# A change to a kernel

A Trainium2 kernel in raw Bass. Each change is traced through the code before it is run; then its result is given, and at the end why.

## The inputs

From the reference program:

~~~python
D_MODEL = 1024
BATCH = 1
SEQ = 256
DEPTH = 2
GRID_W = 64
CTX_LEN = 256
HEAD_DIM = 64
MIX_WIDTH = D_MODEL
RET_WIDTH = MIX_WIDTH // 4
SSD_WIDTH = MIX_WIDTH // 2
NA_WIDTH = MIX_WIDTH - RET_WIDTH - SSD_WIDTH
RET_HEADS = RET_WIDTH // HEAD_DIM
RET_DK = HEAD_DIM
SSD_HEADS = SSD_WIDTH // HEAD_DIM
SSD_HEADDIM = HEAD_DIM
SSD_GROUPS = 2
SSD_STATE = 64
SSD_CONV = 3
NA_HEADS = NA_WIDTH // HEAD_DIM
NA_WIN_ROWS = 8
NA_WIN_COLS = 16
NA_QBLOCK_COLS = 16
NA_KEY_COLS = NA_QBLOCK_COLS + NA_WIN_COLS
SCAN_CHUNK = 128
N_EXPERTS = 16
N_GROUPS = 4
EXPERTS_PER_GROUP = N_EXPERTS // N_GROUPS
TOP_K = 2
D_EXPERT = D_MODEL // 2
ROPE_BASE = 10000.0
EPS = 1e-6
IN_COLS = 4 * RET_WIDTH + 2 * SSD_WIDTH + 2 * SSD_GROUPS * SSD_STATE + 2 * SSD_HEADS + 3 * NA_WIDTH
SSD_XBC = SSD_WIDTH + 2 * SSD_GROUPS * SSD_STATE
SSD_XB = SSD_WIDTH + SSD_GROUPS * SSD_STATE
kernel_name = "hybrid_prefix_retention_ssd_natten_moe"
~~~

The reference program's inputs, by name, type and shape:

~~~text
x: float32 [1, 256, 1024]
c: float32 [1, 1024]
ctx: float32 [1, 256, 1024]
c_ctx: float32 [1024]
w_mod: float32 [2, 1024, 6144]
b_mod: float32 [2, 6144]
norm_mix: float32 [2, 1024]
norm_ffn: float32 [2, 1024]
w_in: float32 [2, 1024, 3088]
w_out: float32 [2, 1024, 1024]
ret_decay_f: float32 [2, 4]
ret_decay_b: float32 [2, 4]
ssd_conv_w: float32 [2, 3, 768]
ssd_conv_b: float32 [2, 768]
ssd_dt_bias_f: float32 [2, 8]
ssd_dt_bias_b: float32 [2, 8]
ssd_a_log_f: float32 [2, 8]
ssd_a_log_b: float32 [2, 8]
ssd_d: float32 [2, 8]
ssd_norm: float32 [2, 512]
na_q_norm: float32 [2, 64]
na_k_norm: float32 [2, 64]
na_rpb: float32 [2, 4, 15, 31]
router_w: float32 [1024, 16]
router_b: float32 [16]
w_gate: float32 [2, 16, 1024, 512]
w_up: float32 [2, 16, 1024, 512]
w_down: float32 [2, 16, 512, 1024]
~~~

## The kernel

This version passes the check below. Parts that the changes do not touch are left out, as marked.

~~~python
from contextlib import ExitStack
import math
import numpy as np
import concourse.bass as bass
from concourse import mybir
F32 = mybir.dt.float32
U32 = mybir.dt.uint32
I32 = mybir.dt.int32
ALU = mybir.AluOpType
ACT = mybir.ActivationFunctionType
AX = mybir.AxisListType
P = 128
D = 1024
KD = D // P
DEPTH = 2
GRID = 64
CTX = 256
SEQ = 256
TOK = CTX + SEQ
NT = TOK // P
HD = 64
RET_H, SSD_H, NA_H = 4, 8, 4
NH = SSD_H + RET_H
STATE = 64
NE = 16
# ... lines 26 to 29 left out
IN_PIECES = (("bc_dt", 2048, 272), ("x", 1536, 512), ("ret_qk", 0, 512), ("ret_vg", 512, 512),
             ("z", 1024, 512), ("na_qk", 2320, 512), ("na_v", 2832, 256))
CAP = P
# ... lines 33 to 39 stand in the diff
C_COS = C_MASK + 64
C_SIN = C_COS + 128
# ... lines 42 to 46 left out
L_BMOD, L_NMIX, L_NFFN, L_CW, L_CB = 0, 48, 56, 64, 82
N_COLP = 88
R_DTB, R_DEC, R_D, R_NQK, R_NORM = 0, 16, 40, 48, 560
N_ROWP = 1072
def shape_constants():
# ... lines 52 to 64 left out
    first = np.clip(q - 8, 0, GRID - 16)
    c[:, C_MASK:C_MASK + GRID] = np.where((k >= first) & (k < first + 16), 0.0, NEG)
    inv = (1.0 / (10000.0 ** (np.arange(16, dtype=np.float32) / 16))).astype(np.float32)
    for n in range(2):
        t = np.arange(P) + n * P
        for axis, pos in enumerate((t // GRID, t % GRID)):
            ang = pos[:, None].astype(np.float32) * inv
            for half in range(2):
                at = n * 64 + axis * 32 + half * 16
# ... lines 74 to 81 left out
def trunk(nc, ins, out):
    x, ctx_in = ins["x"], ins["ctx"]
    es = ExitStack()
    with es:
        sems = {}
        def S(name):
            if name not in sems:
                sems[name] = es.enter_context(nc.semaphore(name))
            return sems[name]
        def per_layer(name, l):
            T = len(tiles(l))
# ... lines 93 to 106 stand in the diff
            table.update(dict.fromkeys(("mf_dve", "mb_pool", "diag_pe"), 2 * T))
# ... lines 108 to 114 stand in the diff
        def upto(name, l, n):
            return n + sum(per_layer(name, m) for m in range(l))
        def sb(name, *shape):
            return es.enter_context(nc.sbuf_tensor(name, [P, *shape], F32))
        h = sb("h", NT, D)
        featT = sb("featT", KD, TOK)
# ... lines 121 to 131 stand in the diff
        stat2 = sb("stat2", 64)
        pw = sb("pw", 64)
# ... lines 134 to 140 stand in the diff
            n = int(np.prod(shape))
            at = cursor[0]
            cursor[0] += n
            assert cursor[0] <= ARENA
# ... lines 145 to 153 left out
        XV = carve(NT, NH * HD)
        at = cursor[0]
# ... lines 156 to 160 left out
        BCT = carve(2, TOK)
        Bt = carve(NT, P)
        retT = carve(4, TOK)
        naT = carve(4, TOK)
        at = cursor[0]
# ... lines 166 to 169 left out
        at = cursor[0]
        Hs = carve(2, NT, 384)
# ... lines 172 to 174 left out
        y2 = carve(NH, HD)
# ... lines 176 to 180 left out
        Mret = carve(RET_H, P)
# ... lines 182 to 186 left out
        at = cursor[0]
        cursor[0] = at_gate
        diag = carve(2, D)
# ... lines 190 to 192 left out
        at = cursor[0]
        dx = carve(SSD_H, HD)
        cursor[0] = at
        PT = carve(2, 4, P)
        bias = carve(NA_H, 6, GRID)
# ... lines 198 to 203 left out
        EX = carve(288)
# ... lines 205 to 212 left out
        slots = [ring[:, 0, :], ring[:, 1, :]] + [carve(SLOT) for _ in range(4)]
# ... lines 214 to 230 left out
        place = carve(NT, NE)
# ... lines 232 to 241 left out
        gathered = [Xg[:, 0, :], diag[:, 0, :]]
        back = gathered + [Yb[:, 0, :], Yb[:, 1, :]]
        ps = es.enter_context(nc.psum_tensor("ps", [P, 8, 512], F32))
        ident = const[:, C_ID:C_ID + P]
# ... lines 246 to 251 stand in the diff
            return ap.rearrange("p (g c) -> p g c", g=2)[:, :, 0:4 * n]
# ... lines 253 to 261 left out
        def spread(ap, n):
            return ap.unsqueeze(2).to_broadcast([P, ap.shape[1], n])
        def repeat(ap, n):
            return ap.unsqueeze(1).to_broadcast([P, n, ap.shape[1]])
        def tiles(l):
            return list(range(NT)) if l < DEPTH - 1 else [2, 3]
        def in_jobs(l):
            jobs = [("bc_dt", "f", 4, "A"), ("bc_dt", "f", 5, "A"), ("bc_dt", "dt", 0, "D")]
            jobs += [("x", "f", f, "A") for f in range(4)]
            jobs += [("ret_qk", "t", t, "D") for t in range(NT)]
            jobs += [("ret_vg", "t", t, "A") for t in range(NT)]
            jobs += [("z", "t", t, "A") for t in tiles(l)]
            jobs += [("na_qk", "t", t, "D") for t in range(NT)]
            jobs += [("na_v", "t", t, "D") for t in range(NT)]
            return jobs
# ... lines 277 to 283 left out
        STATE_STEPS = ((0, 0), (1, 1), (0, 1), (1, 0), (0, 2), (1, 3))
# ... lines 285 to 287 left out
        def att_units(l):
            return [(t, hd) for t in tiles(l) for hd in range(NA_H)]
        def segs(l):
            return [0, 1] if l < DEPTH - 1 else [1]
        def dve_jobs_done(l, name, i):
# ... lines 293 to 309 stand in the diff
            return r * NE + (i * 2 + c)
        def load_rounds(eng, l):
            eng.wait_ge(S("rounds_dve"), upto("rounds_dve", l, 1))
            first = 0
            for m in range(l):
                first = first + eng.value_load(rounds[0:1, m:m + 1], min_val=1, max_val=len(tiles(m)))
            return first, eng.value_load(rounds[0:1, l:l + 1], min_val=1, max_val=len(tiles(l)))
        rows_in = [nc.dram_tensor(f"ffn_rows{l}", (P * len(tiles(l)), D), F32, kind="Internal").ap() for l in range(DEPTH)]
        rows_out = [nc.dram_tensor(f"expert_rows{l}", (NO_ROW + 1, D), F32, kind="Internal").ap() for l in range(DEPTH)]
        block = es.enter_context(nc.Block())
        @block.sync
        def _(sp):
            sp.dma_start(const[:, :], ins["consts"]).then_inc(S("ld_const"), 16)
            sp.dma_start(condT[:, :, :], ins["condT"]).then_inc(S("ld_cond"), 16)
            sp.dma_start(h[:, 0:2, :], ctx_in.rearrange("(t p) d -> p t d", p=P)).then_inc(S("ld_h0"), 16)
            sp.dma_start(h[:, 2:4, :], x.rearrange("(t p) d -> p t d", p=P)).then_inc(S("ld_h1"), 16)
# ... lines 326 to 346 stand in the diff
                for half, dr0 in ((0, 5), (1, 4)):
                    for hd in range(NA_H):
                        base = ((l * NA_H + hd) * 15 + dr0) * 31 + 15 - (GRID - 1)
                        sp.dma_start(bias[64 * half:64 * half + 64, hd, :, :],
# ... lines 351 to 365 stand in the diff
                    k = 8 if j < 2 else 4
# ... lines 367 to 374 stand in the diff
                for c, j in ((0, 2), (1, 0), (1, 1), (1, 2)):
                    load_expert(c, c, j)
                sp.wait_ge(S("turn_act"), upto("turn_act", l, KD))
                sp.dma_start(rows_in[l].rearrange("(t p) d -> p t d", p=P), tokA[:, tiles(l)[0]:NT, :]
                             ).then_inc(S("f_stored"), 16)
                sp.wait_ge(S("zero_pool"), 1)
                sp.dma_start(rows_out[l][NO_ROW:NO_ROW + 1, :].rearrange("o (p c) -> (o p) c", p=P), zero8[:, :]
                             ).then_inc(X("no_row", l), 16)
                first, R = load_rounds(sp, l)
# ... lines 384 to 390 left out
            sp.wait_ge(S("h_end"), upto("h_end", DEPTH - 1, 2))
            for l in range(DEPTH):
                sp.wait_ge(X("no_row", l), 16)
            sp.dma_start(out.rearrange("(t p) d -> p t d", p=P), h[:, 2:4, :]).then_inc(S("stored"), 16)
            sp.wait_ge(S("stored"), 16)
        @block.tensor
        def _(pe):
# ... lines 398 to 417 stand in the diff
                    pe.wait_ge(S("mod_evac"), upto("mod_evac", l, 1))
                for k in range(KD):
                    if k >= 4:
                        pe.wait_ge(S(which + "_evac"), upto(which + "_evac", l, k - 3))
                    for j, t in enumerate(ts):
                        i = tr(ps[:, 1 + k % 4, P * t:P * t + P], tokA[:, t, P * k:P * k + P], ident)
                    i.then_inc(S(which + "_tr"), 1)
            def project(l):
                jobs = in_jobs(l)
                pe.wait_ge(S("a_evac"), upto("a_evac", l, KD))
# ... lines 428 to 436 stand in the diff
                        if d:
                            pe.wait_ge(S("in_dve"), upto("in_dve", l, d))
                    bank = ps[:, n % 4, :]
                    if kind == "f":
# ... lines 441 to 456 left out
            def turn_operands(l):
                jobs = in_jobs(l)
# ... lines 459 to 492 left out
            def states(l):
                pe.wait_ge(S("x_evac"), upto("x_evac", l, 5))
                pe.wait_ge(S("ret_evac"), upto("ret_evac", l, NT))
                for n, (d, t) in enumerate(STATE_STEPS):
# ... lines 497 to 499 left out
                    bank = ps[:, 3 + n % 2, :]
                    for g in range(2):
                        mm(bank[64 * g:64 * g + 64, 0:256], Bt[:, t, 64 * g:64 * g + 64],
                           VW[:, 6 * g:6 * g + 4, :], start=True, stop=True)
                    for r in range(RET_H):
                        i = mm(bank[64 * (r % 2):64 * (r % 2) + 64, 256 + 64 * (r // 2):320 + 64 * (r // 2)],
# ... lines 506 to 511 stand in the diff
                if n > 0:
# ... lines 513 to 515 left out
                for hf in range(2):
# ... lines 517 to 522 stand in the diff
                    s = slice(64 * g, 64 * g + 64)
                    mm(ps[:, 6 + g, 0:P], BCT[s, 0, c], BCT[s, 1, c], start=True, stop=True)
                for r in range(RET_H):
                    s = slice(64 * (r % 2), 64 * (r % 2) + 64)
                    o = P * (1 + r // 2)
                    i = mm(ps[:, 6 + r % 2, o:o + P], retT[s, 2 + r // 2, c], retT[s, r // 2, c],
                           start=True, stop=True)
                i.then_inc(S("sc_pe"), 1)
# ... lines 531 to 561 stand in the diff
                mm(ps[:, 6, :], GT, rf[:, 0:4, :], start=True, stop=False)
                mm(ps[:, 6, :], LT, rbk[:, 0:4, :], start=False, stop=True).then_inc(S("seg_pe"), 1)
                states(l)
                for n, t in enumerate(tiles(l)):
                    scan_tile(l, n, t)
            def attention(l):
                un = att_units(l)
                pe.wait_ge(S("comb_dve"), upto("comb_dve", l, len(tiles(l))))
                def scores(n):
                    t, hd = un[n]
# ... lines 572 to 583 left out
                def turn(n):
                    t, hd = un[n]
# ... lines 586 to 592 left out
                def values(n):
                    t, hd = un[n]
                    nk = NT if t >= 2 else 2
                    pe.wait_ge(S("pt_dve"), upto("pt_dve", l, n + 1))
                    tile = n // NA_H
# ... lines 598 to 604 stand in the diff
                scores(0)
                for n in range(N):
                    if n + 1 < N:
# ... lines 608 to 615 stand in the diff
                for k in range(KD):
                    if k >= 2:
                        pe.wait_ge(S("mixT"), upto("mixT", l, k - 1))
                    for t in ts:
                        i = tr(ps[:, 6 + k % 2, P * t:P * t + P], tokA[:, t, P * k:P * k + P], ident)
# ... lines 621 to 630 stand in the diff
                        for k in range(KD):
                            i = mm(ps[:, 4 + n % 2, :], featT[:, k, P * t:P * t + P], piece(p)[:, k, :],
                                   start=k == 0, stop=k == KD - 1)
                        i.then_inc(S("out_pe"), 1)
                        n += 1
            def gate_rows(l, which):
                pe.wait_ge(S(f"diag{which}"), upto(f"diag{which}", l, len(segs(l))))
# ... lines 638 to 661 left out
            def places(l):
                ts = tiles(l)
                pe.wait_ge(S("chosen_dve"), upto("chosen_dve", l, 1))
                of = lambda t: chosen[:, 4 * (t - ts[0]):4 * (t - ts[0]) + 4, :]
                for t in ts:
                    for u in range(ts[0], t + 1):
                        mm(ps[:, 1, NE * t:NE * t + NE], ONE if u < t else LT, of(u), start=u == ts[0], stop=u == t)
                for t in ts:
                    i = mm(ps[:, 2, 0:NE], ONE, of(t), start=t == ts[0], stop=t == ts[-1])
                i.then_inc(S("pos_pe"), 1)
            def experts(l):
# ... lines 673 to 707 left out
                def down(r, i, c):
# ... lines 709 to 712 left out
                    W = slots[3 * c + 2].rearrange("p (k c) -> p k c", k=4)
# ... lines 714 to 728 left out
                with pe.Fori(0, R) as n_round:
# ... lines 730 to 734 left out
                    pair(r, 0, False)
# ... lines 736 to 743 stand in the diff
                decay_sums(l)
# ... lines 745 to 754 left out
        def _(act):
            A = nc.scalar.activation
            chain = [0]
            def link(ins):
                chain[0] += 1
                ins.then_inc(S("act_chain"), 1)
# ... lines 761 to 766 stand in the diff
            def norm_evac(l, which, ts):
                m = 0 if which == "a" else 1
                act.wait_ge(S("modA"), upto("modA", l, 1))
                for k in range(0, KD):
                    act.wait_ge(S(which + "_tr"), upto(which + "_tr", l, k + 1))
# ... lines 772 to 778 stand in the diff
                nconv = 0
                act.wait_ge(S("pad_zero"), upto("pad_zero", l, 1))
                for n, (name, kind, i, eng) in enumerate(jobs):
                    if eng != "A":
                        continue
                    act.wait_ge(S("in_pe"), upto("in_pe", l, n + 1))
                    bank = ps[:, n % 4, :]
# ... lines 786 to 798 left out
                for n, f in enumerate((4, 5, 0, 1, 2, 3)):
                    act.wait_ge(S("conv_dve"), upto("conv_dve", l, n + 1))
                    dst = xT[:, f, :] if f < 4 else BCT[:, f - 4, :]
# ... lines 802 to 811 left out
            def turn_operands(l):
                for n, f in enumerate((4, 0, 1, 2, 3)):
                    act.wait_ge(S("x_tr"), upto("x_tr", l, n + 1))
                    src = heads(ps[:, 4 + n % 2, :], NT)
                    c = P * f + P * (f // 2)
                    dst = Bt[:, :, :] if f == 4 else XV[:, :, c:c + P]
# ... lines 818 to 828 left out
            def softplus(l):
                act.wait_ge(S("ld_rowp"), upto("ld_rowp", l, 16))
                A(nA[:, :, :], heads(rowp[:, R_DEC:R_DEC + 24], 2), ACT.Exp).then_inc(S("nA_act"), 1)
                act.wait_ge(S("dt_abs"), upto("dt_abs", l, 1))
                link(A(dta[:, :, :], dta[:, :, :], ACT.Exp, scale=-1.0))
                A(dta[:, :, :], dta[:, :, :], ACT.Ln, bias=1.0).then_inc(S("dt_ln"), 1)
            def scan(l):
                act.wait_ge(S("cum_pe"), upto("cum_pe", l, 1))
# ... lines 837 to 842 stand in the diff
                        act.wait_ge(S("mf_dve"), upto("mf_dve", l, 2 * n))
                        act.wait_ge(S("mb_pool"), upto("mb_pool", l, 2 * n))
# ... lines 845 to 856 stand in the diff
                    act.wait_ge(S("mx_dve"), upto("mx_dve", l, n + 1))
                    if n >= 2:
# ... lines 859 to 864 stand in the diff
                for k in range(KD):
                    act.wait_ge(S("mix_tr"), upto("mix_tr", l, k + 1))
                    A(featT[:, k, lo:hi], ps[:, 6 + k % 2, lo:hi], ACT.Identity).then_inc(S("mixT"), 1)
            def gate_rows(l, which):
                act.wait_ge(S(f"row{which}_pe"), upto(f"row{which}_pe", l, 1))
                for seg in segs(l):
                    A(grow[:, seg, :], flat(2 * seg, 1024), ACT.Identity).then_inc(S(f"row{which}"), 1)
# ... lines 872 to 883 left out
            def experts(l):
                first, R = load_rounds(act, l)
# ... lines 886 to 923 left out
            for l in range(DEPTH):
                if l == 0:
                    act.wait_ge(S("ld_h0"), 16)
                    act.wait_ge(S("ld_h1"), 16)
# ... lines 928 to 933 stand in the diff
                softplus(l)
# ... lines 935 to 939 left out
                act.wait_ge(S("res_dve"), upto("res_dve", l, 2 * len(tiles(l))))
# ... lines 941 to 947 left out
        def _(dve):
            V = nc.vector
            chain = [0]
            def link(ins):
                chain[0] += 1
                ins.then_inc(S("dve_chain"), 1)
                dve.wait_ge(S("dve_chain"), chain[0])
            def after(ins, name, l, n):
# ... lines 956 to 968 stand in the diff
                a = slice(ts[0], ts[0] + n)
                dve.wait_ge(S(which + "_sq"), upto(which + "_sq", l, n))
                V.tensor_scalar(stat2[:, a], stat[:, a], 1.0 / D, EPS, ALU.mult, ALU.add
                                ).then_inc(S(which + "_ms"), 1)
                dve.wait_ge(S(which + "_rs"), upto(which + "_rs", l, 1))
# ... lines 974 to 976 left out
            def project(l):
                jobs = in_jobs(l)
                for n, (name, kind, i, eng) in enumerate(jobs):
# ... lines 980 to 982 left out
                    bank = ps[:, n % 4, :]
# ... lines 984 to 993 left out
                    dst = {"ret_qk": qk, "na_qk": nqk, "na_v": nav}[name]
                    V.tensor_copy(dst[:, i, lo:hi], bank[:, lo:hi]).then_inc(S("in_dve"), 1)
            def convolve(l):
                for n, f in enumerate((4, 5, 0, 1, 2, 3)):
                    dve.wait_ge(S("in_act"), upto("in_act", l, n + 1))
# ... lines 999 to 1007 stand in the diff
                                           ).then_inc(S("conv_dve"), 1)
# ... lines 1009 to 1105 left out
            def scan_tail(l, n):
                t = tiles(l)[n]
# ... lines 1108 to 1119 stand in the diff
                dve.wait_ge(S("dx_pool"), upto("dx_pool", l, n + 1))
                link(V.tensor_tensor(ys, ys, heads(line(dx), 2), ALU.add))
                V.tensor_tensor(y2s, ys, heads(tokA[:, t, 256:768], 2), ALU.mult).then_inc(S("yz_dve"), 1)
# ... lines 1123 to 1150 left out
            def attention(l):
# ... lines 1152 to 1168 left out
                def normalise(tile):
                    t = tiles(l)[tile]
# ... lines 1171 to 1177 stand in the diff
                maximum(0)
# ... lines 1179 to 1185 left out
            def gate_diag(l, which):
                if which == 1:
                    dve.wait_ge(S("res_dve"), upto("res_dve", l, 2 * len(tiles(l))))
# ... lines 1189 to 1195 stand in the diff
                n = 0
                for half in range(N_OUT):
                    c = slice(512 * half, 512 * half + 512)
                    for t in ts:
                        dve.wait_ge(S("out_pe"), upto("out_pe", l, n + 1))
                        link(V.tensor_tensor(Pm[:, n % 2, :], grow[:, t // 2, c], ps[:, 4 + n % 2, :], ALU.mult))
                        V.tensor_tensor(h[:, t, c], h[:, t, c], Pm[:, n % 2, :], ALU.add).then_inc(S("res_dve"), 1)
                        n += 1
            def route(l):
                ts = tiles(l)
                T = len(ts)
# ... lines 1207 to 1280 left out
            def experts(l):
# ... lines 1282 to 1332 left out
                with dve.Fori(0, R) as n_round:
# ... lines 1334 to 1346 left out
                    for q in range(2 * T):
# ... lines 1348 to 1351 left out
                        V.scalar_tensor_tensor(tokA[:, t0 + t, :], back[q % 4], gate2[:, n, t0 + t:t0 + t + 1],
                                               tokA[:, t0 + t, :], ALU.mult, ALU.add).then_inc(X("acc_dve", l), 1)
                    dve.wait_ge(X("acc_dve", l), n_round * (2 * T) + 2 * T)
                dve.wait_ge(S("row1"), upto("row1", l, len(segs(l))))
                for t in ts:
                    link(V.tensor_tensor(tokA[:, t, :], tokA[:, t, :], grow[:, t // 2, :], ALU.mult))
# ... lines 1358 to 1364 stand in the diff
                log_decays(l)
# ... lines 1366 to 1371 stand in the diff
                route(l)
# ... lines 1373 to 1376 left out
        def _(pool):
            G = nc.gpsimd
            chain = [0]
            def link(ins):
                chain[0] += 1
                ins.then_inc(S("pool_chain"), 1)
                pool.wait_ge(S("pool_chain"), chain[0])
# ... lines 1384 to 1479 left out
                    pool.wait_ge(S("h_end"), upto("h_end", l - 1, len(tiles(l - 1))))
# ... lines 1481 to 1531 left out
    ins = {k[3:]: nc.dram_tensor(k, v.shape, mybir.dt.from_np(v.dtype), kind="ExternalInput").ap()
           for k, v in arrays.items()}
# ... lines 1534 to 1537 left out
~~~

## The check

Each version is built for the chip and then run in the instruction-level simulator with its race detector on. The run must end, and the outputs must be finite and agree with the reference within bounds. A version can fail by a data race, a semaphore race, a deadlock, NaN or inf, wrong values, a read of memory that it has not written, or a refusal by the build. The simulator fills memory that was never written with NaN and refuses most reads of bytes that still belong to an earlier tile. The race detector takes semaphore waits and drains, with what follows from them, as order. Queue order serves between TensorE's matmuls and transposes, except in the row-tile case below; on another engine it does not order a compute instruction's write after an earlier compute instruction's read, whatever the distance. It also counts as data races, when nothing orders them, two engines on one PSUM bank and 32-partition quadrant, reads included; two matmuls from different row tiles of one tiling mode into one bank and quadrant; and two Pool instructions in which different Q7 cores both read or both write the same 16 partitions, the cores being counted from each operand's start partition. A wait on an engine's compute instruction covers its earlier compute instructions. Most reads of SBUF or PSUM bytes last written under another tensor's name are refused, padding included.

## Change 1, to the kernel above

~~~diff
--- before.py
+++ after.py
@@ -33,7 +33,6 @@
 NO_ROW = NE * CAP
 N_MOD = 12
 N_OUT = 2
-N_STATIC = N_MOD + len(IN_PIECES) + N_OUT
 SLOT = 4096
 C_ID, C_LE, C_GT, C_GE, C_LT, C_ONE, C_DRET, C_FLIP = (P * i for i in range(8))
 C_MASK = 8 * P
@@ -93,14 +92,14 @@
             jobs = in_jobs(l)
             a, d = emptied(jobs, len(jobs))
             table = {
-                "mod_pe": N_MOD, "in_pe": len(jobs), "in_act": a, "in_dve": d, "out_pe": N_OUT * T, "res_dve": N_OUT * T,
+                "mod_pe": mod_units(l), "mod_row": mod_units(l), "in_pe": len(jobs), "in_act": a, "in_dve": d, "out_pe": N_OUT * T, "res_dve": N_OUT * T,
                 "a_sq": NT, "a_hn": NT, "a_tr": KD, "a_evac": KD, "f_sq": T, "f_hn": T, "f_tr": KD, "f_evac": KD,
                 "conv_dve": 6, "conv_act": 6, "x_tr": 5, "x_evac": 5, "ret_tr": NT, "ret_evac": NT, "rope": 2,
                 "na_sq": NT, "na_ss": NT, "na_norm": NT, "naT_tr": NT, "naT_evac": NT,
                 "rf_dve": T + 1, "rb_pool": T + 1, "seg_pe": T + 1, "e_act": T + 1,
                 "vw_dve": 6, "st_pe": 6, "h_dve": 6, "mix_tr": KD, "mixT": KD,
                 "diag0": len(segs(l)), "row0": len(segs(l)), "diag1": len(segs(l)), "row1": len(segs(l)),
-                "ld_colp": 16, "ld_rowp": 16, "ld_bias": 16 * 2 * NA_H,
+                "ld_rowp": 16, "ld_bias": 16 * 2 * NA_H,
             }
             table.update(dict.fromkeys(("sc_pe", "sl_dve", "mret_dve", "v_pool", "y_pe", "comb_dve", "dx_pool", "yz_dve",
                                         "yss_act", "gn_ms", "gn_rs", "na_out", "h_end"), T))
@@ -108,7 +107,7 @@
             table.update(dict.fromkeys(("s_pe", "mx_dve", "p_act", "pt_pe", "pt_dve", "pv_pe"), NA_H * T))
             table.update({"turn_pe": KD, "turn_act": KD, "f_stored": 16, "chosen_dve": 1, "pos_pe": 1, "rounds_dve": 1,
                           "route_dve": 1})
-            table.update(dict.fromkeys(("mod_evac", "modA", "a_ms", "a_rs", "f_ms", "f_rs", "pad_zero", "na_ms", "na_rs",
+            table.update(dict.fromkeys(("mod_turned", "mod_evac", "modA", "a_ms", "a_rs", "f_ms", "f_rs", "pad_zero", "na_ms", "na_rs",
                                         "dt_abs", "dt_ln", "nA_act", "loga", "cum_pe", "ex_act", "bias_dve", "row0_pe",
                                         "row1_pe", "rt_pe", "rt_act", "acc_zero"), 1))
             return table[name]
@@ -121,11 +120,11 @@
         tokA = sb("tokA", NT, D)
         ring = sb("ring", 2, SLOT)
         const = sb("const", N_CONST)
-        colp = sb("colp", N_COLP)
+        colp = sb("colp", DEPTH, N_COLP)
         condT = sb("condT", KD, 2)
         silT = sb("silT", KD, 2)
-        mod = sb("mod", 48, 2)
-        modA = sb("modA", 2, KD, 2)
+        mod = sb("mod", DEPTH, 48, 2)
+        modA = sb("modA", DEPTH, 2, KD, 2)
         rw = sb("rw", KD, NE)
         rb = sb("rb", NE)
         stat = sb("stat", 64)
@@ -134,7 +133,7 @@
         zero8 = sb("zero8", KD)
         slot_i = es.enter_context(nc.sbuf_tensor("slot_i", [P, 2], U32))
         rounds = es.enter_context(nc.sbuf_tensor("rounds", [P, DEPTH], I32))
-        ARENA = 30600
+        ARENA = 30368
         arena = sb("arena", ARENA)
         cursor = [0]
         def carve(*shape):
@@ -246,6 +245,16 @@
         LE, GT, GE, LT, ONE = (const[:, c:c + P] for c in (C_LE, C_GT, C_GE, C_LT, C_ONE))
         def flat(bank, n):
             return ps[:, bank:bank + (n + 511) // 512, :].rearrange("p a b -> p (a b)")[:, 0:n]
+        def scan_out(k, g, place, n=1):
+            half = NH * HD // 2
+            bank, c = divmod((half * g if k == 0 else 2 * half * (1 + g) + half * (k - 1)) + HD * place, 512)
+            assert c + HD * n <= 512
+            return ps[:, bank, c:c + HD * n]
+        def scan_outs(k):
+            all_ = flat(0, 3 * NH * HD)
+            if k == 0:
+                return all_[:, 0:NH * HD].rearrange("p (g h c) -> p g h c", g=2, h=6)
+            return all_[:, NH * HD:].rearrange("p (g k h c) -> p g k h c", g=2, k=2, h=6)[:, :, k - 1, :, :]
         def heads(ap, n):
             return ap.rearrange("p (a b) -> p a b", a=n)
         def ssd(ap, n=1):
@@ -293,17 +302,59 @@
             jobs = in_jobs(l)
             n = next(n for n, q in enumerate(jobs) if q[0] == name and q[2] == i and q[3] == "D")
             return emptied(jobs, n + 1)[1]
-        def piece_uses(l):
-            uses = [("mod_pe", l, n + 1) for n in range(N_MOD)]
-            jobs = in_jobs(l)
-            for name, _, _ in IN_PIECES:
-                last = max(i for i, j in enumerate(jobs) if j[0] == name)
-                uses.append(("in_pe", l, last + 1))
-            nt = len(tiles(l))
-            uses += [("out_pe", l, nt * (n + 1)) for n in range(N_OUT)]
-            return uses
-        def landed(l, n):
-            return 16 * (l * ((N_STATIC + 1 - n % 2) // 2) + n // 2 + 1)
+        def mod_width(l):
+            return 512 if l == 0 else P
+        def mod_units(l):
+            return N_MOD * 512 // mod_width(l)
+        def mod_row(l, u):
+            return ps[0:2, u % 2, :] if l == 0 else ps[0:2, 5, 0:P]
+        def mod_lag(l):
+            return 2 if l == 0 else 1
+        def mod_copy(l, u):
+            at = 512 * (u % 4)
+            return featT.rearrange("p k c -> p (k c)")[0:2, at:at + mod_width(l)]
+        def mod_columns(l):
+            return ps[:, 4, 0:96] if l == 0 else ps[:, 5, 384:480]
+        def mod_at(l, step, n, point=0):
+            if l >= DEPTH:
+                return range(0)
+            ns, na = len(STATE_STEPS) - 2, len(att_units(l - 1))
+            per_point = 2
+            first_att = ns + per_point * 3 * len(tiles(l - 1))
+            if step == "state":
+                return range(n - 2, n - 1) if n >= 2 else range(0)
+            if step == "tile":
+                at = ns + per_point * (3 * n + point)
+                return range(at, at + per_point)
+            left = mod_units(l) - first_att
+            return range(first_att + left * n // na, first_att + left * (n + 1) // na)
+        def static_pieces():
+            p = []
+            for l in range(DEPTH):
+                if l == 0:
+                    p += [("mod", 0, n) for n in range(N_MOD)]
+                p += [("in", l, n) for n in range(len(IN_PIECES))]
+                if l + 1 < DEPTH:
+                    p += [("mod", l + 1, n) for n in range(N_MOD)]
+                p += [("out", l, n) for n in range(N_OUT)]
+            return p
+        def slot_of(piece):
+            g = static_pieces().index(piece)
+            return (2, 3, 4, 0, 1)[g % 5] if g < N_MOD else g % 2
+        def landed(piece):
+            ps_ = static_pieces()
+            return 16 * sum(slot_of(q) == slot_of(piece) for q in ps_[:ps_.index(piece) + 1])
+        def use_of(piece):
+            kind, l, n = piece
+            if kind == "mod":
+                return "mod_pe", l, (n + 1) * 512 // mod_width(l)
+            if kind == "in":
+                return "in_pe", l, 1 + max(i for i, j in enumerate(in_jobs(l)) if j[0] == IN_PIECES[n][0])
+            return "out_pe", l, len(tiles(l)) * (n + 1)
+        def before(piece):
+            ps_ = static_pieces()
+            same = [q for q in ps_[:ps_.index(piece)] if slot_of(q) == slot_of(piece)]
+            return same[-1] if same else None
         def X(name, l):
             return S(f"{name}_{l}")
         def job(r, i, c=0):
@@ -326,21 +377,21 @@
             sp.dma_start(rw[:, :, :], ins["router_w"].rearrange("(k p) e -> p k e", p=P)).then_inc(S("ld_rw"), 16)
             rbt = ins["router_b"]
             sp.dma_start(rb[:, :], bass.AP(rbt.tensor, 0, [[0, P], [1, NE]])).then_inc(S("ld_rb"), 16)
-            def source(l, n):
-                if n < N_MOD:
-                    return ins["w_mod"][l, :, 512 * n:512 * (n + 1)]
-                if n < N_MOD + len(IN_PIECES):
-                    _, c, w = IN_PIECES[n - N_MOD]
-                    return ins["w_in"][l, :, c:c + w]
-                c = 512 * (n - N_MOD - len(IN_PIECES))
-                return ins["w_out"][l, :, c:c + 512]
-            def load_static(l, n):
-                src = source(l, n)
-                w = src.shape[1]
-                dst = slots[n % 2][:, 0:KD * w].rearrange("p (k c) -> p k c", k=KD)
-                sp.dma_start(dst, src.rearrange("(k p) c -> p k c", p=P)).then_inc(S(f"piece{n % 2}"), 16)
+            for l in range(DEPTH):
+                sp.dma_start(colp[:, l, :], ins["colp"][l]).then_inc(S("ld_colp"), 16)
+            def load_static(piece):
+                kind, l, n = piece
+                if kind == "mod":
+                    src = ins["w_mod"][l, :, 512 * n:512 * (n + 1)]
+                elif kind == "in":
+                    _, c, w = IN_PIECES[n]
+                    src = ins["w_in"][l, :, c:c + w]
+                else:
+                    src = ins["w_out"][l, :, 512 * n:512 * (n + 1)]
+                k = slot_of(piece)
+                dst = slots[k][:, 0:KD * src.shape[1]].rearrange("p (k c) -> p k c", k=KD)
+                sp.dma_start(dst, src.rearrange("(k p) c -> p k c", p=P)).then_inc(S(f"piece{k}"), 16)
             def small(l):
-                sp.dma_start(colp[:, :], ins["colp"][l]).then_inc(S("ld_colp"), 16)
                 rp = ins["rowp"]
                 sp.dma_start(rowp, bass.AP(rp.tensor, l * N_ROWP, [[0, P], [1, N_ROWP]])).then_inc(S("ld_rowp"), 16)
                 rpb = ins["na_rpb"]
@@ -351,15 +402,20 @@
                                      bass.AP(rpb.tensor, base, [[1, 64], [31, 6], [1, 64]])
                                      ).then_inc(S("ld_bias"), 16)
             for l in range(DEPTH):
-                uses = piece_uses(l)
                 nt = len(tiles(l))
+                mine = [q for q in static_pieces() if l == (max(q[1] - 1, 0) if q[0] == "mod" else q[1])]
                 if l > 0:
-                    sp.wait_ge(S("h_end"), upto("h_end", l - 1, len(tiles(l - 1))))
-                small(l)
-                for n in range(N_STATIC):
-                    if n >= 2:
-                        sp.wait_ge(S(uses[n - 2][0]), upto(*uses[n - 2]))
-                    load_static(l, n)
+                    sp.wait_ge(S("up_pe"), (first + R) * NE)
+                for m, piece in enumerate(mine):
+                    if l > 0 and m == 2:
+                        sp.wait_ge(S("h_end"), upto("h_end", l - 1, len(tiles(l - 1))))
+                        small(l)
+                    if before(piece) is not None and not (l > 0 and m < 2):
+                        name, ll, value = use_of(before(piece))
+                        sp.wait_ge(S(name), upto(name, ll, value))
+                    load_static(piece)
+                    if l == 0 and m == 4:
+                        small(l)
                 def load_expert(e, c, j):
                     slot = 3 * c + j
                     src = (ins["w_gate"], ins["w_up"], ins["w_down"])[j]
@@ -367,8 +423,9 @@
                     dst = slots[slot].rearrange("p (k c) -> p k c", k=k)
                     w = src[l, e] if isinstance(e, int) else src[l, bass.ds(e, 1)].rearrange("o r c -> (o r) c")
                     sp.dma_start(dst, w.rearrange("(k p) c -> p k c", p=P)).then_inc(S(f"slot{slot}"), 16)
-                for n in (N_STATIC - 2, N_STATIC - 1):
-                    sp.wait_ge(S(uses[n][0]), upto(*uses[n]))
+                for n in range(N_OUT):
+                    name, ll, value = use_of(("out", l, n))
+                    sp.wait_ge(S(name), upto(name, ll, value))
                 load_expert(0, 0, 0)
                 load_expert(0, 0, 1)
                 sp.wait_ge(S("na_out"), upto("na_out", l, nt))
@@ -398,20 +455,36 @@
             mm = nc.tensor.matmul
             tr = nc.tensor.transpose
             pe.wait_ge(S("ld_const"), 16)
-            def piece(n, w=512):
-                return slots[n % 2][:, 0:KD * w].rearrange("p (k c) -> p k c", k=KD)
+            def piece(q, w=512):
+                return slots[slot_of(q)][:, 0:KD * w].rearrange("p (k c) -> p k c", k=KD)
+            def turn_mod(l, u):
+                w = mod_width(l)
+                for f in range(w // P):
+                    c = 2 * (u * w // P + f)
+                    i = tr(mod_columns(l)[:, c:c + 2], mod_copy(l, u)[:, P * f:P * f + P], ident[0:2, 0:2])
+                return i
+            def mod_unit(l, u):
+                n, c = divmod(u * mod_width(l), 512)
+                if c == 0:
+                    pe.wait_ge(S(f"piece{slot_of(('mod', l, n))}"), landed(("mod", l, n)))
+                if u >= mod_lag(l):
+                    pe.wait_ge(S("mod_row"), upto("mod_row", l, u - mod_lag(l) + 1))
+                    turn_mod(l, u - mod_lag(l))
+                for k in range(KD):
+                    i = mm(mod_row(l, u), silT[:, k, :], piece(("mod", l, n))[:, k, c:c + mod_width(l)],
+                           start=k == 0, stop=k == KD - 1)
+                i.then_inc(S("mod_pe"), 1)
+            def mod_end(l):
+                n = mod_units(l)
+                pe.wait_ge(S("mod_row"), upto("mod_row", l, n))
+                for u in range(n - mod_lag(l), n):
+                    i = turn_mod(l, u)
+                i.then_inc(S("mod_turned"), 1)
             def modulation(l):
                 pe.wait_ge(S("sil"), 1)
-                if l > 0:
-                    pe.wait_ge(S("h_end"), upto("h_end", l - 1, len(tiles(l - 1))))
-                for n in range(N_MOD):
-                    pe.wait_ge(S(f"piece{n % 2}"), landed(l, n))
-                    for f in range(4):
-                        c = 4 * n + f
-                        for k in range(KD):
-                            i = mm(ps[:, 0, 2 * c:2 * c + 2], piece(n)[:, k, P * f:P * f + P], silT[:, k, :],
-                                   start=k == 0, stop=k == KD - 1)
-                    i.then_inc(S("mod_pe"), 1)
+                for u in range(mod_units(l)):
+                    mod_unit(l, u)
+                mod_end(l)
             def norm_transpose(l, which, ts):
                 pe.wait_ge(S(which + "_hn"), upto(which + "_hn", l, len(ts)))
                 if which == "a":
@@ -428,9 +501,9 @@
                 for n, (name, kind, i, _) in enumerate(jobs):
                     p = [q[0] for q in IN_PIECES].index(name)
                     w = IN_PIECES[p][2]
-                    W = piece(N_MOD + p, w)
+                    W = piece(("in", l, p), w)
                     if n == 0 or jobs[n - 1][0] != name:
-                        pe.wait_ge(S(f"piece{(N_MOD + p) % 2}"), landed(l, N_MOD + p))
+                        pe.wait_ge(S(f"piece{slot_of(('in', l, p))}"), landed(("in", l, p)))
                     if n >= 4:
                         a, d = emptied(jobs, n - 3)
                         pe.wait_ge(S("in_act"), upto("in_act", l, a))
@@ -506,6 +579,8 @@
                                qk[:, t, 256 + 64 * r:320 + 64 * r], VW[:, 6 * (r % 2) + 4 + r // 2, :],
                                start=True, stop=True)
                     i.then_inc(S("st_pe"), 1)
+                    for u in mod_at(l + 1, "state", n):
+                        mod_unit(l + 1, u)
             def scan_tile(l, n, t):
                 pe.wait_ge(S("rf_dve"), upto("rf_dve", l, n + 2))
                 pe.wait_ge(S("rb_pool"), upto("rb_pool", l, n + 2))
@@ -517,6 +592,8 @@
                     mm(ps[:, 6 + hf, :], GT, rf[:, 4 * hf:4 * hf + 4, :], start=True, stop=False)
                     i = mm(ps[:, 6 + hf, :], LT, rbk[:, 4 * hf:4 * hf + 4, :], start=False, stop=True)
                 i.then_inc(S("seg_pe"), 1)
+                for u in mod_at(l + 1, "tile", n, 0):
+                    mod_unit(l + 1, u)
                 pe.wait_ge(S("e_act"), upto("e_act", l, n + 2))
                 c = slice(P * t, P * t + P)
                 for g in range(2):
@@ -531,31 +608,36 @@
                 if n > 0:
                     pe.wait_ge(S("comb_dve"), upto("comb_dve", l, n))
                 for d in dirs_of(t):
-                    b = 2 + 2 * d
                     pe.wait_ge(S("h_dve"), upto("h_dve", l, 6))
                     for g in range(2):
                         s = slice(64 * g, 64 * g + 64)
-                        mm(ps[:, b + g, 0:256], BCT[s, 1, c], Hs[s, d, t, 0:256], start=True, stop=True)
+                        for place in (0, 2):
+                            mm(scan_out(1 + d, g, place, 2), BCT[s, 1, c], Hs[s, d, t, HD * place:HD * (place + 2)],
+                               start=True, stop=True)
                     for r in range(RET_H):
                         s = slice(64 * (r % 2), 64 * (r % 2) + 64)
-                        mm(ps[:, b + r % 2, 256 + 64 * (r // 2):320 + 64 * (r // 2)], retT[s, r // 2, c],
+                        mm(scan_out(1 + d, r % 2, 4 + r // 2), retT[s, r // 2, c],
                            Hs[s, d, t, 256 + 64 * (r // 2):320 + 64 * (r // 2)], start=True, stop=True)
+                for u in mod_at(l + 1, "tile", n, 1):
+                    mod_unit(l + 1, u)
                 pe.wait_ge(S("v_pool"), upto("v_pool", l, n + 1))
                 for g in range(2):
                     pe.wait_ge(S("mf_dve"), upto("mf_dve", l, 2 * n + g + 1))
                     pe.wait_ge(S("mb_pool"), upto("mb_pool", l, 2 * n + g + 1))
                     for j in range(4):
                         hd = 4 * g + j
-                        o = ps[:, g, 64 * j:64 * j + 64]
+                        o = scan_out(0, g, j)
                         mm(o, Mf[:, g, j, :], Vf[:, hd, :], start=True, stop=False)
                         i = mm(o, Mb[:, g, j, :], Vb[:, hd, :], start=False, stop=True)
                     i.then_inc(S("diag_pe"), 1)
                 pe.wait_ge(S("mret_dve"), upto("mret_dve", l, n + 1))
                 for r in range(RET_H):
                     g, o = r // 2, 256 + 64 * (r % 2)
-                    i = mm(ps[:, g, o:o + 64], Mret[:, r, :], XV[:, t, 384 * g + o:384 * g + o + 64],
+                    i = mm(scan_out(0, g, 4 + r % 2), Mret[:, r, :], XV[:, t, 384 * g + o:384 * g + o + 64],
                            start=True, stop=True)
                 i.then_inc(S("y_pe"), 1)
+                for u in mod_at(l + 1, "tile", n, 2):
+                    mod_unit(l + 1, u)
             def scan(l):
                 pe.wait_ge(S("rf_dve"), upto("rf_dve", l, 1))
                 pe.wait_ge(S("rb_pool"), upto("rb_pool", l, 1))
@@ -598,7 +680,7 @@
                     if n % NA_H == 0 and tile >= 2:
                         pe.wait_ge(S("na_out"), upto("na_out", l, tile - 1))
                     for b in range(nk):
-                        i = mm(ps[:, 4 + tile % 2, 64 * hd:64 * hd + 64], PT[:, n % 2, b, :],
+                        i = mm(ps[:, 4 + 2 * (tile % 2), 64 * hd:64 * hd + 64], PT[:, n % 2, b, :],
                                nav[:, b, 64 * hd:64 * hd + 64], start=b == 0, stop=b == nk - 1)
                     i.then_inc(S("pv_pe"), 1)
                 N = len(un)
@@ -608,8 +690,12 @@
                         scores(n + 1)
                     if n >= 1:
                         values(n - 1)
+                    for u in mod_at(l + 1, "unit", n):
+                        mod_unit(l + 1, u)
                     turn(n)
                 values(N - 1)
+                if l + 1 < DEPTH:
+                    mod_end(l + 1)
             def output(l):
                 ts = tiles(l)
                 pe.wait_ge(S("na_out"), upto("na_out", l, len(ts)))
@@ -621,10 +707,12 @@
                     i.then_inc(S("mix_tr"), 1)
                 gate_rows(l, 0)
                 pe.wait_ge(S("mixT"), upto("mixT", l, KD))
+                if l + 1 < DEPTH:
+                    pe.wait_ge(S("mod_evac"), upto("mod_evac", l + 1, 1))
                 n = 0
                 for half in range(N_OUT):
-                    p = N_MOD + len(IN_PIECES) + half
-                    pe.wait_ge(S(f"piece{p % 2}"), landed(l, p))
+                    p = ("out", l, half)
+                    pe.wait_ge(S(f"piece{slot_of(p)}"), landed(p))
                     for t in ts:
                         if n >= 2:
                             pe.wait_ge(S("res_dve"), upto("res_dve", l, n - 1))
@@ -736,8 +824,8 @@
                     with pe.Fori(1, NE // 2 - 1) as i:
                         pair(r, i, False)
                     pair(r, NE // 2 - 1, True)
+            modulation(0)
             for l in range(DEPTH):
-                modulation(l)
                 norm_transpose(l, "a", range(NT))
                 project(l)
                 turn_operands(l)
@@ -761,6 +849,10 @@
                 act.wait_ge(S("act_chain"), chain[0])
             act.wait_ge(S("ld_cond"), 16)
             A(silT[:, :, :], condT[:, :, :], ACT.Silu).then_inc(S("sil"), 1)
+            def mod_rows(l, units):
+                for u in units:
+                    act.wait_ge(S("mod_pe"), upto("mod_pe", l, u + 1))
+                    A(mod_copy(l, u), mod_row(l, u), ACT.Identity).then_inc(S("mod_row"), 1)
             def square_rows(l, which, ts):
                 for t in ts:
                     A(tokA[:, t, :], h[:, t, :], ACT.Square, accum_out=stat[:, t:t + 1]).then_inc(S(which + "_sq"), 1)
@@ -772,7 +864,7 @@
                     for n, seg in enumerate((segs(l) if which == 'f' else [0, 1])):
                         c = slice(CTX * seg, CTX * seg + CTX)
                         i = A(featT[:, k, c], ps[:, 1 + k % 4, c], ACT.Identity,
-                              scale=modA[:, m, k, seg:seg + 1], bias=mod[:, 24 * m + k, seg:seg + 1])
+                              scale=modA[:, l, m, k, seg:seg + 1], bias=mod[:, l, 24 * m + k, seg:seg + 1])
                     i.then_inc(S(which + "_evac"), 1)
             def project(l):
                 jobs = in_jobs(l)
@@ -837,6 +929,8 @@
                 A(EX, ps[:, 2, 0:288], ACT.Exp).then_inc(S("ex_act"), 1)
                 act.wait_ge(S("seg_pe"), upto("seg_pe", l, 1))
                 A(Eret[:, :, :], heads(ps[:, 6, :], 4), ACT.Exp).then_inc(S("e_act"), 1)
+                for n in range(len(STATE_STEPS)):
+                    mod_rows(l + 1, mod_at(l + 1, "state", n))
                 def decays(n):
                     act.wait_ge(S("seg_pe"), upto("seg_pe", l, n + 2))
                     if n > 0:
@@ -845,12 +939,18 @@
                     A(E[:, :, :], heads(flat(6, 1024), SSD_H), ACT.Exp).then_inc(S("e_act"), 1)
                 ts = tiles(l)
                 decays(0)
+                for point in range(3):
+                    mod_rows(l + 1, mod_at(l + 1, "tile", 0, point))
                 for n in range(len(ts)):
                     if n + 1 < len(ts):
                         decays(n + 1)
+                        mod_rows(l + 1, mod_at(l + 1, "tile", n + 1, 0))
                     act.wait_ge(S("yz_dve"), upto("yz_dve", l, n + 1))
                     A(heads(sq, 2), ssd(line(y2), HD), ACT.Square,
                       accum_out=stat[:, 8 + n:9 + n]).then_inc(S("yss_act"), 1)
+                    if n + 1 < len(ts):
+                        for point in (1, 2):
+                            mod_rows(l + 1, mod_at(l + 1, "tile", n + 1, point))
             def attention(l):
                 for n, (t, hd) in enumerate(att_units(l)):
                     keys = TOK if t >= 2 else CTX
@@ -859,6 +959,7 @@
                         act.wait_ge(S("pt_pe"), upto("pt_pe", l, n - 1))
                     A(Pm[:, n % 2, 0:keys], ps[:, n % 2, 0:keys], ACT.Exp, bias=nmx[:, n:n + 1],
                       accum_out=nsum[:, n:n + 1]).then_inc(S("p_act"), 1)
+                    mod_rows(l + 1, mod_at(l + 1, "unit", n))
             def mixT(l):
                 ts = tiles(l)
                 lo, hi = P * ts[0], P * ts[-1] + P
@@ -928,6 +1029,8 @@
                 else:
                     act.wait_ge(S("h_end"), upto("h_end", l - 1, NT))
                 square_rows(l, "a", range(NT))
+                if l == 0:
+                    mod_rows(0, range(mod_units(0)))
                 norm_evac(l, "a", range(NT))
                 project(l)
                 na_norm(l)
@@ -956,13 +1059,13 @@
                 ins.then_inc(S(name), 1)
                 dve.wait_ge(S(name), upto(name, l, n))
             def modulation(l):
-                dve.wait_ge(S("ld_colp"), upto("ld_colp", l, 16))
-                dve.wait_ge(S("mod_pe"), upto("mod_pe", l, N_MOD))
-                after(V.tensor_tensor(mod[:, :, :], heads(ps[:, 0, 0:96], 48),
-                                      spread(colp[:, L_BMOD:L_BMOD + 48], 2), ALU.add), "mod_evac", l, 1)
+                dve.wait_ge(S("ld_colp"), 16 * DEPTH)
+                dve.wait_ge(S("mod_turned"), upto("mod_turned", l, 1))
+                after(V.tensor_tensor(mod[:, l, :, :], heads(mod_columns(l), 48),
+                                      spread(colp[:, l, L_BMOD:L_BMOD + 48], 2), ALU.add), "mod_evac", l, 1)
                 for m, c in ((0, L_NMIX), (1, L_NFFN)):
-                    i = V.scalar_tensor_tensor(modA[:, m, :, :], mod[:, 24 * m + 8:24 * m + 16, :], 1.0,
-                                               spread(colp[:, c:c + 8], 2), ALU.add, ALU.mult)
+                    i = V.scalar_tensor_tensor(modA[:, l, m, :, :], mod[:, l, 24 * m + 8:24 * m + 16, :], 1.0,
+                                               spread(colp[:, l, c:c + 8], 2), ALU.add, ALU.mult)
                 i.then_inc(S("modA"), 1)
             def norm_rows(l, which, ts):
                 n = len(ts)
@@ -999,9 +1102,9 @@
                     full = l < DEPTH - 1 or f != 5
                     dst = heads(xT[:, f, :] if f < 4 else BCT[:, f - 4, :], 2)
                     sg = slice(0, 2) if full else slice(1, 2)
-                    w = [colp[:, L_CW + 3 * f + j:L_CW + 3 * f + j + 1] for j in range(3)]
+                    w = [colp[:, l, L_CW + 3 * f + j:L_CW + 3 * f + j + 1] for j in range(3)]
                     src = [xpad[:, f, sg, j:j + CTX] for j in range(3)]
-                    link(V.tensor_scalar(dst[:, sg, :], src[0], w[0], colp[:, L_CB + f:L_CB + f + 1],
+                    link(V.tensor_scalar(dst[:, sg, :], src[0], w[0], colp[:, l, L_CB + f:L_CB + f + 1],
                                          ALU.mult, ALU.add))
                     link(V.scalar_tensor_tensor(dst[:, sg, :], src[1], w[1], dst[:, sg, :], ALU.mult, ALU.add))
                     V.scalar_tensor_tensor(dst[:, sg, :], src[2], w[2], dst[:, sg, :], ALU.mult, ALU.add
@@ -1108,12 +1211,11 @@
                 dve.wait_ge(S("y_pe"), upto("y_pe", l, n + 1))
                 ds = dirs_of(t)
                 places = lambda v: v.rearrange("p (g h) c -> p g h c", g=2)
-                bank2 = lambda b: ps[:, b:b + 2, 0:384].rearrange("p g (h c) -> p g h c", h=6)
                 for k, d in enumerate(ds):
                     at = 48 * d + NH * t
-                    link(V.tensor_tensor(places(y if k == 0 else y2), bank2(2 + 2 * d),
+                    link(V.tensor_tensor(places(y if k == 0 else y2), scan_outs(1 + d),
                                          spread2(heads(EX[:, at:at + NH], 2), HD), ALU.mult))
-                after(V.tensor_tensor(places(y), places(y), bank2(0), ALU.add), "comb_dve", l, n + 1)
+                after(V.tensor_tensor(places(y), places(y), scan_outs(0), ALU.add), "comb_dve", l, n + 1)
                 if len(ds) == 2:
                     link(V.tensor_tensor(y[:, :, :], y[:, :, :], y2[:, :, :], ALU.add))
                 ys, y2s = ssd(line(y), HD), ssd(line(y2), HD)
@@ -1171,7 +1273,7 @@
                     c = slice(NA_H * tile, NA_H * tile + NA_H)
                     dve.wait_ge(S("pv_pe"), upto("pv_pe", l, NA_H * (tile + 1)))
                     link(V.reciprocal(nrec[:, c], nsum[:, c]))
-                    o = V.tensor_tensor(heads(tokA[:, t, 768:1024], NA_H), heads(ps[:, 4 + tile % 2, 0:256], NA_H),
+                    o = V.tensor_tensor(heads(tokA[:, t, 768:1024], NA_H), heads(ps[:, 4 + 2 * (tile % 2), 0:256], NA_H),
                                         spread(nrec[:, c], HD), ALU.mult)
                     o.then_inc(S("na_out"), 1)
                 N = len(un)
@@ -1189,7 +1291,7 @@
                 for seg in segs(l):
                     c = 24 * which + 16
                     V.tensor_tensor(heads(diag[:, seg, :], KD), repeat(ident, KD),
-                                    spread(mod[:, c:c + 8, seg], P), ALU.mult).then_inc(S(f"diag{which}"), 1)
+                                    spread(mod[:, l, c:c + 8, seg], P), ALU.mult).then_inc(S(f"diag{which}"), 1)
             def residual(l):
                 dve.wait_ge(S("row0"), upto("row0", l, len(segs(l))))
                 ts = tiles(l)
@@ -1358,7 +1460,8 @@
                     V.tensor_tensor(h[:, t, :], h[:, t, :], tokA[:, t, :], ALU.add).then_inc(S("h_end"), 1)
             dve.wait_ge(S("ld_const"), 16)
             for l in range(DEPTH):
-                modulation(l)
+                if l == 0:
+                    modulation(0)
                 norm_rows(l, "a", range(NT))
                 project(l)
                 na_norm(l)
@@ -1366,6 +1469,8 @@
                 scan(l)
                 attention(l)
                 gate_diag(l, 0)
+                if l + 1 < DEPTH:
+                    modulation(l + 1)
                 residual(l)
                 norm_rows(l, "f", tiles(l))
                 gate_diag(l, 1)
~~~

### Trace

1. The hunks, in order.
- `N_STATIC` goes; `per_layer` gains `mod_row`, `mod_turned`; `mod_pe` counts `mod_units(l)`; `ld_colp` leaves.
- `colp`, `mod`, `modA` gain a `DEPTH` axis; `ARENA` 30600 → 30368.
- `scan_out`/`scan_outs` pack scan outputs into flat PSUM from bank 0.
- Helpers `mod_row`, `mod_copy` (in `featT`), `mod_columns`, `mod_at`, `slot_of`, `landed`, `use_of`, `before`.
- SP: both `colp` loads first; pieces go to slots 0–4; new loop waits.
- PE: `mod_unit`, `turn_mod`, `mod_end`; layer-1 units inside states, scan, attention; attention output in banks 4/6; `mod_evac` wait in `output`.
- ACT: `mod_rows`. DVE: `modulation` reads `mod_columns`; `modulation(1)` follows `gate_diag(0, 0)`.

2. Space. Growth is 88 + 96 + 32 = 216 words; the arena gives back 232, a net fall of 64 bytes. Whether the carves fit 30368 depends on lines left out.

3. Pieces. Order: g 0–11 mod 0, 12–18 in 0, 19–30 mod 1, 31–32 out 0, 33–39 in 1, 40–41 out 1. Slots for g 0–11: 2,3,4,0,1,2,3,4,0,1,2,3; then g % 2. g 5 waits `mod_pe` ≥ 1 (use of g 0). g 12 (slot 0) follows g 8, `mod_pe` ≥ 9, `landed` = 48. g 19 (slot 1) follows g 17 through `in_pe`; g 21 waits `upto("mod_pe", 1, 4)` = 16; g 31 waits for g 29: 12 + 44 = 56. One DMA per semaphore is in flight, so each wait has one meaning. For g 33, 34 the order is `up_pe` ≥ `(first + R) * NE`; the `up_pe` increments are left out.

4. Does `small(0)`, issued after g 4, collide with slots 2–4 in the arena? Slots 2–4 are carved 4096 words each after line 205, in flight up to g 11. The cursor resets that place them against `rowp` and `bias` are left out. `small(1)` keeps its `h_end` wait.

5. Layer-0 units: width 512, 12 units, lag 2. Unit u writes `ps[0:2, u % 2, :]`, 512 fp32 columns, one bank, stationary `silT[:, k, :]` of shape [128, 2]. Unit 2 waits `mod_row` ≥ 1, so ACT has read bank 0 before the rewrite; ACT reads bank 1 meanwhile. `mod_copy` uses four 512-word places; ACT's write of unit 4 follows `mod_pe` ≥ 5, issued on PE after `turn_mod(0, 0)` in unit 2. Transposes: [2,128] → `ps[:, 4, c:c+2]`, c from 0 to 2·(44+3) = 94, filling all 96 columns. `a_evac` writes into `featT` follow `modA`, hence `mod_turned`. This part holds.

6. Layer-1 unit count: width 128, 48 units. `ns` = 4, `first_att` = 4 + 2·3·4 = 28. States n = 2..5 give units 0..3; tiles give 4..27; 16 attention units share 20: n = 0 gives 28, n = 15 gives range(46, 48). ACT walks the same ascending order. For l = 1, `mod_at(2, …)` returns `range(0)` first.

7. Bank 5 holds both `mod_row` (columns 0:128, partitions 0:2) and `mod_columns` (384:480). Unit u waits `mod_row` ≥ 12 + u, so ACT's read of u−1 is over before transposes and matmuls; ACT reads u after `mod_pe` ≥ 13 + u. Do the `start=True` matmuls spoil transposed columns? The Trainium skill, "PSUM — Partial Sum Buffer", states that a first matmul clears bits and leaves data. Transposes precede each group, never fall inside it. Unit 0 has no wait of its own; bank 5's earlier reader (`x_evac`, `4 + n % 2`) is covered by the `x_evac` ≥ 5 wait at the top of `states`. Other readers in `turn_operands` are left out. `featT` was last read by PE's `project`, before `mod_pe`.

8. Row tiles in bank 5: the transpose contracts 2 partitions, the matmul 128, all from row 0. They are the same row position, and differing modes fall outside the stated rule, which names different row tiles of one mode.

9. `scan_out` addresses, half = 384. k=0: g0 0–383 (bank 0), g1 384–767 (places 0,1 in bank 0, places 2–5 in bank 1). k=1: g0 768–1151, g1 1536–1919. k=2: g0 1152–1535, g1 1920–2303. Two-head writes: 768, 896 (ends 1024), 1152, 1280, 1536, 1664, 1920 (ends 2048), 2048: the assert holds each time. Row tile 0 (g0) lands in banks 1, 2; row tile 64 (g1) in banks 3, 4; they never share a bank. `scan_outs` reads 768 + 768g + 384(k−1), the same addresses. k=0 groups open and close in pairs, so bits are not cleared mid-group. The top is 2304, bank 4 column 256; bank 5 is free. All writes follow `comb_dve` ≥ n.

10. Tile 0's writes into banks 1–4 against states readers: banks 3/4 are covered by `h_dve` ≥ 6 when `dirs_of(t)` is non-empty; bank 2's `EX` read precedes `e_act` on ACT. Other tiles of the scan wrote banks 2 and 3 before too.

11. Deadlock in the scan? ACT: `Eret`, state rows 0..3, `decays(0)`, rows 4..9, `decays(1)`, rows 10,11, wait `yz_dve` ≥ 1, rows 12..15. PE states step 3 waits `mod_row` for unit 0; ACT reaches it after `seg_pe` ≥ 1, issued before `states`. Tile 1: PE units 10, 11, then `comb_dve` ≥ 1, unit 12 (needs row 11), unit 13 needs row 12, behind `yz_dve` ≥ 1. That needs `scan_tail(0)`, after `y_pe` ≥ 1, already given. If DVE runs tile 1's head work before the tail, it needs `sc_pe` ≥ 2, issued before point 1; the `comb_dve` wait already forces the tail ahead of point 1. Then `yz_dve` needs only `dx_pool`. Tile 0: unit 5 needs row 4, behind `decays(0)`, needing `seg_pe` ≥ 2, just issued. Row 9 needs PE past `y_pe`, needing `mf_dve` from `e_act` ≥ 2, earlier on ACT. No cycle shows.

12. Attention. PE trip n: scores(n+1), values(n−1), units, turn(n). ACT: Exp(n), rows of trip n. Trip 3's second unit needs its first row, behind Exp(3), needing `mx_dve` from scores(3) and `pt_pe` ≥ 2, both issued. Closed. Outputs in banks 4, 6: values(0) comes after `comb_dve` and after waits passing through ACT, past `decays(3)`'s read of banks 6/7. Does `turn` use bank 6? Its lines are left out; `output` writes bank 6 after `na_out` ≥ 4.

13. `mixT` overwrites `featT` after `mix_tr`, issued after `mod_end(1)`. DVE reads `ps[:, 5, 384:480]` after `mod_turned` ≥ 2; ACT's last bank-5 read precedes it through `mod_row` ≥ 60. Out matmuls into banks 4/5 wait `mod_evac` ≥ 2. `gate_rows` runs before that wait; ACT reads `flat(2 * seg, 1024)`, banks 0–3 only. `diag0` is incremented ahead of `modulation(1)`, so no cycle. `ld_colp` ≥ 32 is the full count. `modA` ≥ 2 serves layer 1; `gate_diag` reads `mod` after the `after` self-wait.

14. Removed wait: PE's `h_end` in `modulation(1)`. `norm_transpose(1, "a")` waits `a_hn`, which follows `a_sq`, which follows ACT's `h_end` wait, so the order survives.

15. Weighing. No printed line gives a certain fault. Open possibilities rest on unprinted lines: arena overlap of slots 2–4 with `small(0)`, the `up_pe` count, banks used by `turn`. The riskiest printed access is PE and ACT sharing bank 5 at lag 1, closed by `pe.wait_ge(S("mod_row"), upto("mod_row", l, u - mod_lag(l) + 1))`. The forecast is a pass, a data race being the likeliest alternative.

Verdict before the run: it passes the check (chance of passing: 66 in 100).

### Result

The version passed the check.

## Why change 1 passed

A near version failed with a data race:

~~~text
PsumBankConflict: PSUM bank conflict (core 0): PE WRITE(ps) and the earlier PE WRITE(ps) both use PSUM bank 3, partitions 0-31, and nothing orders them: the earlier instruction is PE instruction #576 and engine PE is only synchronized with PE instructions through #559. PSUM collision: two Tensor Engine matmuls from different row tiles (stationary operands at SBUF partitions 0 and 64, tiling mode 64x128) write the same PSUM bank quadrant (partitions 0-127 and 0-127) without ordering. The PE array runs different row tiles of one tiling mode concurrently; on trn2 this is NRT error 1004 (PSUM_COLLISION) at 4 or more fp32 columns per matmul and silently wrong sums at 1-2 columns.
[cut]
~~~

From that version to this one:

~~~diff
--- before.py
+++ after.py
@@ -247,9 +247,13 @@
             return ps[:, bank:bank + (n + 511) // 512, :].rearrange("p a b -> p (a b)")[:, 0:n]
         def scan_out(k, g, place, n=1):
-            bank, c = divmod(NH * HD * k + NH * HD // 2 * g + HD * place, 512)
+            half = NH * HD // 2
+            bank, c = divmod((half * g if k == 0 else 2 * half * (1 + g) + half * (k - 1)) + HD * place, 512)
             assert c + HD * n <= 512
             return ps[:, bank, c:c + HD * n]
         def scan_outs(k):
-            return flat(0, 2560)[:, NH * HD * k:NH * HD * (k + 1)]
+            all_ = flat(0, 3 * NH * HD)
+            if k == 0:
+                return all_[:, 0:NH * HD].rearrange("p (g h c) -> p g h c", g=2, h=6)
+            return all_[:, NH * HD:].rearrange("p (g k h c) -> p g k h c", g=2, k=2, h=6)[:, :, k - 1, :, :]
         def heads(ap, n):
             return ap.rearrange("p (a b) -> p a b", a=n)
@@ -1208,10 +1212,9 @@
                 ds = dirs_of(t)
                 places = lambda v: v.rearrange("p (g h) c -> p g h c", g=2)
-                outs = lambda k: scan_outs(k).rearrange("p (g h c) -> p g h c", g=2, h=6)
                 for k, d in enumerate(ds):
                     at = 48 * d + NH * t
-                    link(V.tensor_tensor(places(y if k == 0 else y2), outs(1 + d),
+                    link(V.tensor_tensor(places(y if k == 0 else y2), scan_outs(1 + d),
                                          spread2(heads(EX[:, at:at + NH], 2), HD), ALU.mult))
-                after(V.tensor_tensor(places(y), places(y), outs(0), ALU.add), "comb_dve", l, n + 1)
+                after(V.tensor_tensor(places(y), places(y), scan_outs(0), ALU.add), "comb_dve", l, n + 1)
                 if len(ds) == 2:
                     link(V.tensor_tensor(y[:, :, :], y[:, :, :], y2[:, :, :], ALU.add))
~~~

The tightest place is the packing of the scan outputs into banks 0–4, which frees bank 5 for the modulation units. The state matmuls take their stationary operand from `slice(64 * g, 64 * g + 64)`, so g = 0 and g = 1 are different row tiles, with no semaphore between them. The message states the rule: row tiles of one tiling mode run concurrently and may not write one bank and quadrant unordered. The Trainium skill, "PSUM — Partial Sum Buffer", says the same.

The near version used `NH * HD * k + NH * HD // 2 * g`. For k = 1, g0 covers 768–1151 and g1 1152–1535, sharing bank 2. For k = 2, g0 covers 1536–1919 and g1 starts at 1920, sharing bank 3. The message names bank 3 and stationary partitions 0 and 64, which fits a g0 and a g1 matmul of k = 2, the only `scan_out` writes into bank 3 in that version; `dirs_of` is left out, and the bank 2 clash is not shown by a run.

The passing line, `2 * half * (1 + g) + half * (k - 1)`, groups by g first: g0 holds 768–1535 (banks 1, 2), g1 holds 1536–2303 (banks 3, 4). The boundary 1536 is a bank edge. `scan_outs` reads the same order through `(g k h c)`.

On a chip. No chip run of this version is shown, and a pass in the simulator leaves that open.

The trace in hindsight. One clause of step 7 is false as written: unit 0 does have a wait, on its piece semaphore (`c == 0`); it lacks only the `mod_row` wait. Step 9 decided it: its addresses recount correctly, and its split of row tile 0 into banks 1, 2 and row tile 64 into banks 3, 4 is exactly what the near version lacked. Step 7 closed the sharing of bank 5; step 15 ranked that as the riskiest access, while the near run points at the step 9 layout. Steps 2, 3, 4, 7, 10 and 12 rested partly on left-out lines: the arena fit, the `up_pe` count, slots 2–4 against `small(0)`, other bank readers, `dirs_of`, the banks of `turn`. The pass settles these for the simulator and the build only.

To carry over. When matmul outputs are repacked into flat PSUM offsets, compute the bank of each output per row tile (stationary operand at partition 0 versus 64) and check that no bank and quadrant holds unordered writes from both in one tiling mode.
